# A change to a kernel

A Trainium2 kernel in Tile. Each change is traced through the code before it is run; then its result is given, and at the end why.

## The reference

~~~python
import jax, jax.numpy as jnp
from jax import lax
import numpy as np
D_MODEL = 1024
BATCH = 1
SEQ = 2048
DEPTH = 2
CHUNK = 64
PLE_DIM = 256
N_A = DEPTH // 2
N_B = DEPTH - N_A
POOL_WINDOWS = (2, 4, 8, 16)
N_POOL_GROUPS = len(POOL_WINDOWS)
POOL_GROUP_DIM = D_MODEL // N_POOL_GROUPS
POOL_WMAX = max(POOL_WINDOWS)
SB_HEADS = 16
SB_HEAD_DIM = D_MODEL // SB_HEADS
SB_SCALE = SB_HEAD_DIM ** -0.5
Q_BLOCK = 128
EPS = 1e-6
kernel_name = "yoco_pool_stickbreaking_hybrid"
def rms_norm(x, g):
    xf = x.astype(jnp.float32)
    y = xf * lax.rsqrt(jnp.mean(xf * xf, axis=-1, keepdims=True) + EPS)
    return (y * g.astype(jnp.float32)).astype(x.dtype)
def pool_mixer(h, w_in, w_group, scale, w_out):
    B, S, _ = h.shape
    u, z = jnp.split(h @ w_in, 2, axis=-1)
    u = u.reshape(B, S, N_POOL_GROUPS, POOL_GROUP_DIM)
    uf = u.astype(jnp.float32)
    cs = jnp.cumsum(uf, axis=1)
    cs_ext = jnp.pad(cs, ((0, 0), (POOL_WMAX, 0), (0, 0), (0, 0)))
    pos1 = jnp.arange(1, S + 1)
    means = []
    for g, w in enumerate(POOL_WINDOWS):
        lo = cs_ext[:, POOL_WMAX - w: POOL_WMAX - w + S, g]
        cnt = jnp.minimum(pos1, w).astype(jnp.float32)[None, :, None]
        means.append((cs[:, :, g] - lo) / cnt)
    pooled = (jnp.stack(means, axis=2) - uf).astype(h.dtype)
    mixed = jnp.einsum('bsgc,gcd->bsgd', pooled, w_group).reshape(B, S, D_MODEL) * scale
    return (mixed * jax.nn.silu(z)) @ w_out
def split_heads(t):
    B, S, _ = t.shape
    return t.reshape(B, S, SB_HEADS, SB_HEAD_DIM).transpose(0, 2, 1, 3)
def stick_breaking_attention(q, k, v):
    S = q.shape[2]
    outs = []
    for blk in range(S // Q_BLOCK):
        t0 = blk * Q_BLOCK
        L = t0 + Q_BLOCK
        logits = jnp.einsum('bhtd,bhsd->bhts', q[:, :, t0:L], k[:, :, :L]).astype(jnp.float32) * SB_SCALE
        t_idx = t0 + jnp.arange(Q_BLOCK)[:, None]
        s_idx = jnp.arange(L)[None, :]
        mask = s_idx < t_idx
        log_keep = jnp.where(mask, jax.nn.log_sigmoid(-logits), 0.0)
        later = lax.cumsum(log_keep, axis=log_keep.ndim - 1, reverse=True) - log_keep
        log_a = jax.nn.log_sigmoid(logits) + later
        a = jnp.where(mask, jnp.exp(log_a), 0.0)
        outs.append(jnp.einsum('bhts,bhsd->bhtd', a.astype(v.dtype), v[:, :, :L]))
    return jnp.concatenate(outs, axis=2)
def setup_inputs(seed: int = 0) -> dict:
    key = jax.random.key(seed)
    ks = jax.random.split(key, 20)
    D, C = D_MODEL, POOL_GROUP_DIM
    f32 = jnp.float32
    def nrm(k, shape, fan_in, gain=1.0):
        return jax.random.normal(k, shape, f32) * (gain * fan_in ** -0.5)
    def gain(k, shape):
        return 1.0 + 0.05 * jax.random.normal(k, shape, f32)
    return {
        "x": jax.random.normal(ks[0], (BATCH, SEQ, D), f32),
        "p": jax.random.normal(ks[1], (DEPTH, BATCH, SEQ, PLE_DIM), f32),
        "a_norm": gain(ks[2], (N_A, D)),
        "a_w_in": nrm(ks[3], (N_A, D, 2 * D), D),
        "a_w_group": nrm(ks[4], (N_A, N_POOL_GROUPS, C, C), C),
        "a_scale": gain(ks[5], (N_A, D)),
        "a_w_out": nrm(ks[6], (N_A, D, D), D, 0.5),
        "kv_norm": gain(ks[7], (D,)),
        "w_kv": nrm(ks[8], (D, 2 * D), D),
        "k_norm": gain(ks[9], (SB_HEAD_DIM,)),
        "b_norm": gain(ks[10], (N_B, D)),
        "b_w_in": nrm(ks[11], (N_B, D, 2 * D), D),
        "b_q_norm": gain(ks[12], (N_B, SB_HEAD_DIM)),
        "b_w_out": nrm(ks[13], (N_B, D, D), D, 0.5),
        "ple_w": nrm(ks[14], (DEPTH, PLE_DIM, D), PLE_DIM, 0.5),
        "ple_gate_w": nrm(ks[15], (DEPTH, D, D), D),
    }
def reference(x, p, a_norm, a_w_in, a_w_group, a_scale, a_w_out, kv_norm, w_kv, k_norm,
              b_norm, b_w_in, b_q_norm, b_w_out, ple_w, ple_gate_w):
    B, S, _ = x.shape
    k_sh = v_sh = None
    for i in range(DEPTH):
        if i < N_A:
            h = rms_norm(x, a_norm[i])
            x = x + pool_mixer(h, a_w_in[i], a_w_group[i], a_scale[i], a_w_out[i])
        else:
            j = i - N_A
            if j == 0:
                kv_in = rms_norm(x, kv_norm)
                k_all, v_all = jnp.split(kv_in @ w_kv, 2, axis=-1)
                k_sh = rms_norm(split_heads(k_all), k_norm)
                v_sh = split_heads(v_all)
            h = rms_norm(x, b_norm[j])
            q, z = jnp.split(h @ b_w_in[j], 2, axis=-1)
            q = rms_norm(split_heads(q), b_q_norm[j])
            o = stick_breaking_attention(q, k_sh, v_sh)
            o = o.transpose(0, 2, 1, 3).reshape(B, S, D_MODEL)
            x = x + (o * jax.nn.silu(z)) @ b_w_out[j]
        x = x + (p[i] @ ple_w[i]) * jax.nn.sigmoid(x @ ple_gate_w[i])
    return x
_drawn_inputs = setup_inputs
def setup_inputs(seed=0):
    import zlib
    import numpy as np
    out = dict(_drawn_inputs(seed))
    spreads = {}
    factors = {'a_norm': 3.169,
     'a_scale': 4.426,
     'kv_norm': 6.002,
     'k_norm': 8.0,
     'b_norm': 5.954,
     'b_q_norm': 8.0}
    for name, (base, spread) in spreads.items():
        noise = np.random.default_rng([zlib.crc32(name.encode()), seed]).standard_normal(out[name].shape)
        drawn = base * np.exp(spread * noise) if base else spread * noise
        out[name] = __import__('jax').numpy.asarray(drawn.astype(out[name].dtype))
    for name, factor in factors.items():
        out[name] = (out[name] * factor).astype(out[name].dtype)
    return out
~~~

## The kernel

This version passes the check below.

~~~python
import heapq
from collections import deque
from contextlib import ExitStack
import concourse.bass as bass
import concourse.tile as tile
from concourse import mybir
from concourse._compat import with_exitstack
from concourse.masks import make_identity
F32 = mybir.dt.float32
F32R = mybir.dt.float32r
AF = mybir.ActivationFunctionType
ALU = mybir.AluOpType
AX = mybir.AxisListType
P = 128
D = 1024
S = 2048
KT = D // P
NH = 16
HD = 64
W5 = 512
WB = 256
NSUB = S // W5
EPS = 1e-6
WIN = (2, 4, 8, 16)
HALO = 16
UNITS = 9
LAG_T, LAG_G = 3, 4
def f(ap):
    return ap.bitcast(F32)
@with_exitstack
def trunk_kernel(ctx, tc, x, p, a_norm, wu_t, wz_a, w_group, a_scale, a_w_out, kv_norm, w_kv,
                 k_norm, b_norm, b_w_q, b_w_z, b_q_norm, b_w_out, ple_a, ple_b, gate_a, gate_b, out):
    nc = tc.nc
    V, A, G = nc.vector, nc.scalar, nc.gpsimd
    state = {"solo": True, "boot": True, "hold": False, "turn": 0, "lo": 0}
    class T:
        @staticmethod
        def matmul(*a, **k):
            return held_in_order(nc.tensor.matmul(*a, **k))
        @staticmethod
        def transpose(*a, **k):
            return held_in_order(nc.tensor.transpose(*a, **k))
    def held_in_order(ins):
        return tc.keep_in_program_order(ins) if state["hold"] else ins
    waiting = []
    time = {"now": 0, "seq": 0}
    def after(n, do):
        heapq.heappush(waiting, (time["now"] + n, time["seq"], do))
        time["seq"] += 1
    def store(n, **k):
        after(n, lambda: nc.sync.dma_start(**k))
    def pass_time(n=1):
        time["now"] += n
        while waiting and waiting[0][0] <= time["now"]:
            heapq.heappop(waiting)[2]()
    def timed(gen):
        for _ in gen:
            pass_time()
            yield
    cp = ctx.enter_context(tc.tile_pool(name="cp", bufs=1))
    dram = ctx.enter_context(tc.tile_pool(name="dram", bufs=1, space=bass.MemoryType.DRAM))
    ident = cp.tile([P, P], F32, name="ident")
    make_identity(nc, ident)
    ones = cp.tile([P, 1], F32, name="ones")
    V.memset(ones, 1.0)
    floor = cp.tile([P, W5], F32, name="floor")
    V.memset(floor, 0.0)
    G.affine_select(out=floor[:, W5 - P :], in_=floor[:, W5 - P :], pattern=[[-1, P]], compare_op=ALU.is_gt,
                    fill=1.0, base=0, channel_multiplier=1)
    neghalf = cp.tile([P, 8], F32, name="neghalf")
    V.memset(neghalf, -0.5)
    rcnt = cp.tile([P, 4, HALO], F32, name="rcnt")
    for g, w in enumerate(WIN):
        V.memset(rcnt[:, g, :], 1.0 / w)
        for i in range(w - 1):
            V.memset(rcnt[:, g, i : i + 1], 1.0 / (i + 1))
    g_a = cp.tile([P, KT], F32, name="g_a")
    gains = cp.tile([P, 3 * KT], F32, name="gains")
    g_s, g_b, g_kv = (gains[:, i * KT : (i + 1) * KT] for i in range(3))
    gqk = cp.tile([P, 1], F32, name="gqk")
    gs = cp.tile([P, 2], F32, name="gs")
    halo = [[cp.tile([P, HALO], F32, name=f"halo{o}_{i}") for i in range(2)] for o in range(KT)]
    for o in range(KT):
        V.memset(halo[o][0], 0.0)
    def scratch(name, shape):
        return dram.tile(shape, F32, name=name)
    x2d = [[scratch(f"x2d{s}_{o}", [P, W5]) for o in range(KT)] for s in range(NSUB)]
    zd = [[scratch(f"zd{s}_{o}", [P, W5]) for o in range(KT)] for s in range(NSUB)]
    od = [[scratch(f"od{s}_{o}", [P, 2, W5]) for o in range(KT)] for s in range(NSUB)]
    qd = [[scratch(f"qd{s}_{h}", [2, HD, W5]) for h in range(NH)] for s in range(NSUB)]
    kd = [[scratch(f"kd{s}_{h}", [2, HD, W5]) for h in range(NH)] for s in range(NSUB)]
    vd = [[scratch(f"vd{s}_{b}", [8, P, 4, P]) for b in range(2)] for s in range(NSUB)]
    ve = [[scratch(f"ve{s}_{b}", [4, W5]) for b in range(2)] for s in range(NSUB)]
    pool = ctx.enter_context(tc.tile_pool(name="pool", bufs=2))
    psum = ctx.enter_context(tc.tile_pool(name="psum", bufs=2, space=bass.MemoryType.PSUM))
    def flat(tag, bufs, dt=F32):
        return lambda nm, dt=dt: pool.tile([P, W5], dt, tag=tag, name=nm, bufs=bufs)
    io = flat("io", 4)
    tmp_ = lambda nm: pool.tile([P, HALO + W5], F32, tag="tmp", name=nm, bufs=6)
    tmp = lambda nm: tmp_(nm)[:, 0:W5]
    row = flat("row", 6)
    keyt = flat("kk", 2, F32R)
    valt = flat("vv", 3, F32R)
    qryt = flat("q", 4, F32R)
    ppt = flat("pp", 9)
    pair = lambda nm: pool.tile([P, 2, W5], F32R, tag="act", name=nm, bufs=16)
    t4 = lambda nm: pool.tile([P, 2, W5], F32R, tag="t4", name=nm, bufs=3)
    att = lambda nm: pool.tile([P, 2, W5], F32R, tag="at", name=nm, bufs=3)
    def bank(tag, nm):
        return psum.tile([P, W5], F32, tag=tag, name=nm)
    def dense():
        if not state["solo"]:
            return bank("psd", "psd")
        state["turn"] += 1
        return bank(("psd", "psl", "pso")[state["turn"] % 3], "psd")
    def turned():
        return bank("psa", "pst").rearrange("q (j t) -> q j t", j=4)
    def rsqrt_mean(out_ap, ss, n, tag):
        w = ss.shape[-1]
        ms = pool.tile([P, w], F32, tag=tag + "ms", name="ms")
        G.tensor_scalar(out=ms, in0=ss, scalar1=1.0 / n, scalar2=EPS, op0=ALU.mult, op1=ALU.add)
        G.tensor_tensor(out=out_ap, in0=ms, in1=neghalf[:, 0:w], op=ALU.pow)
    def booted(ins):
        if state["boot"]:
            tc.keep_in_program_order(ins)
    def split(pr, src, lo):
        A.copy(out=pr[:, 0], in_=src)
        lo.tensor_tensor(out=pr[:, 1], in0=src, in1=f(pr[:, 0]), op=ALU.subtract)
    once = {}
    plan = []
    later = []
    wq = {"out": 0, "back": 0, "cap": 1}
    held = deque()
    def put_split(pr, raw, kts, gain):
        if gain is None:
            A.copy(out=pr[:, 0], in_=raw)
            state["lo"] += 1
            (G if state["lo"] % 3 and not state["boot"] else V).tensor_tensor(out=pr[:, 1], in0=raw, in1=f(pr[:, 0]), op=ALU.subtract)
            return
        for i, kt in enumerate(kts):
            g = gain[:, kt : kt + 1]
            booted(A.activation(out=pr[:, 0, i], in_=raw[:, i], func=AF.Identity, scale=g))
            booted(V.scalar_tensor_tensor(out=pr[:, 1, i], in0=raw[:, i], scalar=g, in1=f(pr[:, 0, i]),
                                          op0=ALU.mult, op1=ALU.subtract))
    def unit(key, src, kts, n, gain, keep):
        kk = len(kts)
        pr = pool.tile([P, 2, kk, n], F32R, tag="wpair", name="wpair", bufs=UNITS)
        if key in once:
            nc.sync.dma_start(out=f(pr), in_=once[key])
            return pr, kts
        raw = io("wraw").rearrange("q (k n) -> q k n", k=kk)
        booted(nc.sync.dma_start(out=raw, in_=src[:, kts[0] : kts[-1] + 1]))
        def finish():
            put_split(pr, raw, kts, gain)
            if keep:
                store(70, out=once[key], in_=f(pr))
        if keep:
            once[key] = scratch(f"once{len(once)}", [P, 2, kk, n])
        if state["boot"]:
            later.append(finish)
        else:
            finish()
        return pr, kts
    def pump():
        while wq["out"] < len(plan) and wq["out"] - wq["back"] < wq["cap"]:
            key, src, kts, n, gain, keep = plan[wq["out"]]
            if src is None and (key not in once or wq["out"] < first_chunk):
                return
            held.append(unit(key, src, kts, n, gain, keep))
            wq["out"] += 1
    def take(n):
        pump()
        return [held.popleft() for _ in range(n)]
    def give_back():
        wq["back"] += 1
        pump()
    PAIRS = [(0, 1), (2, 3), (4, 5), (6, 7)]
    def plan_block(nm, src, b, gain=None, keep=False, order=PAIRS):
        for kts in order:
            plan.append(((nm, b, kts), None if src is None else src[b], kts, WB, gain, keep))
    def plan_wide(nm, src, b, gain, keep):
        for kt in range(KT):
            plan.append(((nm, b, kt), src[b], (kt,), W5, gain, keep))
    def plan_kvq(s, b):
        keep = s >= b
        plan_wide("q", b_w_q, b, g_b, keep)
        plan_wide("k", w_kv, b, g_kv, keep)
        plan_wide("v", w_kv, 2 + b, g_kv, keep)
    def plan_group(g):
        plan.append((("wg", g), w_group[g], (0, 1), WB, None, False))
    def plan_post():
        for b in range(4):
            plan_block("bo", b_w_out, b)
        for b in range(4):
            plan_block("bg", gate_b, b)
            plan_block("bl", ple_b, b, order=PAIRS[:1])
    for s in range(NSUB):
        for g in (3, 2, 1, 0):
            if s == 0:
                plan_group(g)
            plan_block("za", wz_a, g, g_a, True)
            plan_block("wf", None, g)
        for b in range(4):
            plan_block("ao", a_w_out, b, keep=True, order=PAIRS[::-1])
        for b in range(4):
            plan_block("ag", gate_a, b, keep=True)
            plan_block("al", ple_a, b, keep=True, order=PAIRS[:1])
        if s:
            plan_kvq(s, 0)
        for b in range(4):
            plan_block("zb", b_w_z, b, g_b, True)
        if not s:
            plan_kvq(s, 0)
        plan_kvq(s, 1)
        if s == 0:
            first_chunk = len(plan)
    for c in range(NSUB):
        plan_post()
    def product(ps, us, acts, c0, back):
        n = len(acts)
        i = 0
        for u, kts in us:
            for e, kt in enumerate(kts):
                hi, lo = (u[:, l, e, c0 : c0 + P] for l in range(2))
                T.matmul(ps, hi, acts[kt][:, 0], start=(i == 0), stop=False)
                yield
                T.matmul(ps, hi, acts[kt][:, 1], start=False, stop=False)
                yield
                i += 1
                T.matmul(ps, lo, acts[kt][:, 0], start=False, stop=(i == n))
                if back and e == len(kts) - 1:
                    give_back()
                yield
    def product2(pss, us, acts):
        n = sum(len(kts) for _, kts in us)
        i = [0, 0]
        for part, back in ((us[:-1], False), (us[-1:], True)):
            for k in range(2):
                for u, kts in part:
                    for e, kt in enumerate(kts):
                        hi, lo = (u[:, l, e, k * P : k * P + P] for l in range(2))
                        T.matmul(pss[k], hi, acts[kt][:, 0], start=(i[k] == 0), stop=False)
                        yield
                        T.matmul(pss[k], hi, acts[kt][:, 1], start=False, stop=False)
                        yield
                        i[k] += 1
                        T.matmul(pss[k], lo, acts[kt][:, 0], start=False, stop=(i[k] == n))
                        yield
        for _ in us:
            give_back()
    maps = {}
    def fold_load(g):
        raws = {}
        for h in range(2):
            for c in range(2):
                raws[c, h] = io("uraw")
                nc.sync.dma_start(out=raws[c, h], in_=wu_t[2 * g + c, :, h * W5 : (h + 1) * W5])
        fold_split(g, raws)
    def fold_split(g, raws):
        parts = maps[g] = {}
        for h in range(2):
            for c in range(2):
                hi, lo = ppt("uh", F32R), ppt("ul", F32R)
                booted(A.copy(out=hi, in_=raws[c, h]))
                booted(V.tensor_tensor(out=lo, in0=raws[c, h], in1=f(hi), op=ALU.subtract))
                parts[c, h] = (hi, lo)
    def fold(g):
        parts = maps.pop(g)
        (wg, _), = take(1)
        for kts in PAIRS:
            ps = dense().rearrange("q (e n) -> q e n", e=2)
            for e, kt in enumerate(kts):
                ks = slice(kt % 4 * P, kt % 4 * P + P)
                for c in range(2):
                    for l, r in ((0, 0), (1, 0), (0, 1)):
                        T.matmul(ps[:, e], parts[c, kt // 4][l][:, ks], wg[:, r, c],
                                 start=(c == 0 and l == r), stop=(c == 1 and r == 1))
                        yield
            pr = pool.tile([P, 2, 2, WB], F32R, tag="wpair", name="wpair", bufs=UNITS)
            for e, kt in enumerate(kts):
                gn = g_a[:, kt : kt + 1]
                booted(A.activation(out=pr[:, 0, e], in_=ps[:, e], func=AF.Identity, scale=gn))
                booted(V.scalar_tensor_tensor(out=pr[:, 1, e], in0=ps[:, e], scalar=gn, in1=f(pr[:, 0, e]),
                                              op0=ALU.mult, op1=ALU.subtract))
            assert plan[wq["out"]][0] == ("wf", g, kts) and wq["out"] - wq["back"] < UNITS
            held.append((pr, kts))
            wq["out"] += 1
            d = once["wf", g, kts] = scratch(f"wf{g}_{kts[0]}", [P, 2, 2, WB])
            store(60, out=d, in_=f(pr))
        give_back()
    def bcast(r, nm):
        ps = turned()
        for j in range(4):
            T.transpose(ps[:, j, :], r[:, j : j + 1].to_broadcast([P, P]), ident)
        rb = pool.tile([P, W5], F32, tag="rb", name="rb" + nm, bufs=2)
        A.copy(out=rb, in_=ps.rearrange("q j t -> q (j t)"))
        return rb
    def token_norm(total, nm):
        ps = turned()
        for j in range(4):
            T.matmul(ps[:, 0, j : j + 1], total[:, j * P : (j + 1) * P], ones, start=True, stop=True)
        return rooted(ps, nm)
    def rooted(ps, nm):
        ss = pool.tile([P, 4], F32, tag="ss" + nm, name="ss")
        A.copy(out=ss, in_=ps[:, 0, 0:4])
        r = pool.tile([P, 4], F32, tag="r" + nm, name="r")
        rsqrt_mean(r, ss, D, nm)
        return r
    def gather_squares(ck, nm, o, src):
        if o == 0:
            ck[nm] = pool.tile([P, W5], F32, tag="acc", name="acc", bufs=1)
            A.activation(out=ck[nm], in_=src, func=AF.Square)
            return
        sq = tmp("sq")
        A.activation(out=sq, in_=src, func=AF.Square)
        G.tensor_tensor(out=ck[nm], in0=ck[nm], in1=sq, op=ALU.add)
    chunk = [{} for _ in range(NSUB)]
    first_x, first_u = [], {}
    def load_first():
        two = [t4("u0") for _ in range(2)]
        for h in range(2):
            for c in range(2):
                first_u[c, h] = f(two[h])[:, c]
                ins = (nc.scalar if c else nc.sync).dma_start(out=first_u[c, h],
                                                             in_=wu_t[6 + c, :, h * W5 : (h + 1) * W5])
                if not c:
                    booted(ins)
            if h == 0:
                pump()
        nc.scalar.dma_start(out=g_a, in_=a_norm)
        for o in range(KT):
            xin = (qryt, ppt, keyt, valt)[(0, 2, 0, 3, 0, 2, 0, 3)[o]]("xin", F32)
            ins = (nc.scalar if o == 1 else nc.sync).dma_start(out=xin, in_=x[o * P : (o + 1) * P, 0:W5])
            if o != 1:
                booted(ins)
            first_x.append(xin)
            if o in (3, 5, 7):
                wq["cap"] += 1
                pump()
        wq["cap"] = UNITS
        pump()
    def cast_first(os):
        for o in os:
            pr = pair("xp")
            booted(A.copy(out=pr[:, 0], in_=first_x[o]))
            booted(V.tensor_tensor(out=pr[:, 1], in0=first_x[o], in1=f(pr[:, 0]), op=ALU.subtract))
            chunk[0].setdefault("x", []).append(pr)
    def square_first(i):
        if i == 0:
            chunk[0]["sums"] = turned()
        sq = tmp("sq")
        booted(A.activation(out=sq, in_=first_x[i], func=AF.Square))
        for j in range(4):
            T.matmul(chunk[0]["sums"][:, 0, j : j + 1], sq[:, j * P : (j + 1) * P], ones,
                     start=(i + j == 0), stop=(i == KT - 1 and j == 3))
    def root_first():
        chunk[0]["r1"] = rooted(chunk[0].pop("sums"), "x")
    def norm_first():
        chunk[0]["rb1"] = bcast(chunk[0].pop("r1"), "x")
    def warm():
        ps = bank("pso", "warm")
        for _ in range(3):
            T.matmul(ps, ident, floor, start=True, stop=True)
    def boot():
        state["hold"] = True
        load_first()
        warm()
        later.pop(0)()
        fold_split(3, first_u)
        run = fold(3)
        def folds(n):
            for _ in range(n):
                next(run, None)
        cast_first(range(4))
        folds(13)
        later.pop(0)()
        cast_first((4, 5))
        later.pop(0)()
        cast_first((6, 7))
        later.pop(0)()
        later.pop(0)()
        folds(36)
        for dst, v in ((g_s, a_scale), (g_b, b_norm), (g_kv, kv_norm), (gs[:, 0:1], k_norm), (gs[:, 1:2], b_q_norm)):
            nc.sync.dma_start(out=dst, in_=v)
        booted(V.scalar_tensor_tensor(out=gqk, in0=gs[:, 1:2], scalar=HD ** -0.5, in1=gs[:, 0:1],
                                      op0=ALU.mult, op1=ALU.mult))
    def prep(s):
        ck = chunk[s]
        ck["x"] = []
        for o in range(KT):
            xin = io("xin")
            nc.sync.dma_start(out=xin, in_=x[o * P : (o + 1) * P, s * W5 : (s + 1) * W5])
            pr = pair("xp")
            split(pr, xin, G)
            ck["x"].append(pr)
            gather_squares(ck, "acc1", o, xin)
            yield
        r = token_norm(ck["acc1"], "x")
        yield
        ck["rb1"] = bcast(r, "x")
        yield
    def silu(ps, rb):
        zr, sg = tmp("zr"), tmp("sg")
        V.tensor_tensor(out=zr, in0=ps, in1=rb, op=ALU.mult)
        A.activation(out=sg, in_=zr, func=AF.Sigmoid)
        G.tensor_tensor(out=zr, in0=zr, in1=sg, op=ALU.mult)
        return zr
    def pooled(s, o, ps, zr):
        ck, g = chunk[s], o // 2
        win = WIN[g]
        ub, us = tmp_("ub"), tmp_("us")
        G.tensor_copy(out=ub[:, 0:HALO], in_=halo[o][s % 2])
        V.tensor_tensor(out=ub[:, HALO:], in0=ps, in1=ck["rb1"], op=ALU.mult)
        G.tensor_copy(out=halo[o][(s + 1) % 2], in_=ub[:, W5 : W5 + HALO])
        cur, lo, sh = ub, 0, 1
        while sh < win:
            lo += sh
            n = HALO + W5 - sh
            V.tensor_tensor(out=us[:, lo:][:, ::-1], in0=cur[:, lo:][:, ::-1], in1=cur[:, lo - sh : n][:, ::-1],
                            op=ALU.add)
            cur, sh = us, sh * 2
        if s == 0:
            t0 = pool.tile([P, HALO], F32, tag="t0", name="t0")
            V.tensor_tensor(out=t0, in0=us[:, HALO : 2 * HALO], in1=rcnt[:, g], op=ALU.mult)
        po = us[:, HALO:]
        V.scalar_tensor_tensor(out=po, in0=po, scalar=1.0 / win, in1=ub[:, HALO:], op0=ALU.mult, op1=ALU.subtract)
        if s == 0:
            V.tensor_tensor(out=po[:, 0:HALO], in0=t0, in1=ub[:, HALO : 2 * HALO], op=ALU.subtract)
        V.scalar_tensor_tensor(out=po, in0=po, scalar=g_s[:, o : o + 1], in1=zr, op0=ALU.mult, op1=ALU.mult)
        pr = pair("mp")
        split(pr, po, G if o > 1 else V)
        ck["m"][o] = pr
    def hooked(gen, hooks):
        for n, _ in enumerate(gen):
            for h in hooks.get(n, ()):
                h()
            yield
    def mixer_first():
        ck = chunk[0]
        ck["m"] = {}
        us = take(4)
        pss = [dense(), dense()]
        yield from product(pss[0], us, ck["x"], 0, 0)
        hooks = {15 + 3 * i: [lambda i=i: square_first(i)] for i in range(3)}
        yield from hooked(product(pss[1], us, ck["x"], P, 1), hooks)
        us = take(4)
        zs = []
        hooks = {3 * i: [lambda i=i: square_first(3 + i)] for i in range(5)}
        hooks[12] += [root_first] + later
        later.clear()
        hooks |= {21: [norm_first], 22: [lambda: zs.extend(silu(ps, ck["rb1"]) for ps in pss)]}
        for k in range(2):
            ps = dense()
            yield from hooked(product(ps, us, ck["x"], k * P, k), {} if k else hooks)
            pooled(0, 6 + k, ps, zs[k])
        state["boot"] = state["hold"] = False
        fold_load(2)
        while later:
            later.pop(0)()
    def mixer(s):
        ck = chunk[s]
        if s == 0:
            yield from mixer_first()
        else:
            ck["m"] = {}
        for g in (3, 2, 1, 0)[s == 0 :]:
            if s == 0:
                yield from fold(g)
            us, zs = take(4), []
            for k in range(2):
                ps = dense()
                yield from product(ps, us, ck["x"], k * P, k)
                zs.append(silu(ps, ck["rb1"]))
            if s == 0 and g:
                fold_load(g - 1)
            us = take(4)
            for k in range(2):
                ps = dense()
                yield from product(ps, us, ck["x"], k * P, k)
                pooled(s, 2 * g + k, ps, zs[k])
    def out_steps(acts, residual):
        res, ahead = [], deque()
        def request(o):
            if o < KT:
                xr = io("xr")
                nc.sync.dma_start(out=xr, in_=residual(o))
                ahead.append(xr)
        request(0)
        request(1)
        for b in range(4):
            us = take(4)
            pss = [dense(), dense()] if b == 0 else []
            if pss:
                yield from product2(pss, us, acts)
            for k in range(2):
                if pss:
                    ps = pss[k]
                else:
                    ps = dense()
                    yield from product(ps, us, acts, k * P, k)
                xr = ahead.popleft()
                request(2 * b + k + 2)
                V.tensor_tensor(out=xr, in0=ps, in1=xr, op=ALU.add)
                pr = pair("x1")
                split(pr, xr, V if k else G)
                res.append(pr)
        return res
    def load_ple(l, c):
        ple = []
        for k in range(2):
            pin = io("pin")
            nc.sync.dma_start(out=pin, in_=p[l, k * P : (k + 1) * P, c * W5 : (c + 1) * W5])
            pr = pair("ple")
            split(pr, pin, V)
            ple.append(pr)
        return ple
    def gate_steps(x1, ple, put, ahead=lambda: None):
        for b in range(4):
            us, ul = take(4), take(1)
            if b == 1:
                ahead()
            pss = [dense(), dense()] if b == 0 else []
            if pss:
                yield from product2(pss, us, x1)
            for k in range(2):
                o = 2 * b + k
                xj = tmp("xj")
                G.tensor_tensor(out=xj, in0=f(x1[o][:, 0]), in1=f(x1[o][:, 1]), op=ALU.add)
                if pss:
                    ps = pss[k]
                else:
                    ps = dense()
                    yield from product(ps, us, x1, k * P, k)
                sg = tmp("sg")
                A.activation(out=sg, in_=ps, func=AF.Sigmoid)
                pl = dense()
                yield from product(pl, ul, ple, k * P, k)
                V.tensor_tensor(out=sg, in0=pl, in1=sg, op=ALU.mult)
                V.tensor_tensor(out=sg, in0=sg, in1=xj, op=ALU.add)
                put(o, sg)
    lag = []
    STEPS = []
    for j in (0, 2):
        STEPS += [(j, kt) for kt in range(4)]
        STEPS += [(j + i, kt + 4 * (1 - i)) for kt in range(4) for i in (1, 0)]
        STEPS += [(j + 1, kt) for kt in range(4, KT)]
    def kvq(s, kind, b):
        ck = chunk[s]
        us = take(KT)
        banks, early = {}, []
        for j, kt in STEPS:
            tk = slice(j * P, (j + 1) * P)
            if kt == 0:
                banks[j] = dense()
            u = us[kt][0]
            for xh, wh in ((0, 0), (1, 0), (0, 1)):
                T.matmul(banks[j], ck["x2"][kt][:, xh, tk], u[:, wh, 0], start=(kt == 0 and xh == wh),
                         stop=(kt == KT - 1 and wh == 1))
                if j == 3 and wh:
                    give_back()
                yield
            if lag and (j, kt) in ((1, 2), (1, 6), (2, 2), (3, 1)):
                lag.pop(0)()
            if kt < KT - 1:
                continue
            done = [(j, banks.pop(j))]
            if "r2" not in ck:
                qs = row("qs")
                A.copy(out=qs, in_=done[0][1])
                early.append((j, qs))
                if j == 0:
                    continue
                ck["r2"] = token_norm(ck["acc2"], "y")
                done = early
            for i, ps in done:
                rj = ck["r2"][:, i : i + 1]
                (valued if kind == "v" else keyed)(s, kind, b, i, ps, rj)
    def valued(s, kind, b, j, ps, rj):
        vr = row("vr")
        A.activation(out=vr, in_=ps, func=AF.Identity, scale=rj)
        vs = tmp("vs")
        before = chunk[s].get("vr") if j else None
        def shift():
            for lo, hi in ((0, 112), (112, P - 1)):
                nc.sync.dma_start(out=vs[lo + 1 : hi + 1], in_=vr[lo:hi])
            if j:
                nc.sync.dma_start(out=vs[0:1], in_=before[P - 1 : P])
            elif s:
                nc.sync.dma_start(out=vs[0:1], in_=ve[s - 1][b][3:4])
            nc.sync.dma_start(out=ve[s][b][j : j + 1], in_=vr[P - 1 : P])
        if not (s or j):
            V.memset(vs[0:1], 0.0)
        chunk[s]["vr"] = vr
        after(12, shift)
        after(40, lambda: differences(s, b, j, vr, vs))
    def differences(s, b, j, vr, vs):
        G.tensor_tensor(out=vs, in0=vs, in1=vr, op=ALU.subtract)
        vs = vs.rearrange("q (h d) -> q h d", d=HD)
        vv = t4("vv").rearrange("q l (h d) -> q (l h d)", d=HD).rearrange("q (h l d) -> q h l d", l=2, d=HD)
        A.copy(out=vv[:, :, 0, :], in_=vs)
        V.tensor_tensor(out=vv[:, :, 1, :], in0=vs, in1=f(vv[:, :, 0, :]), op=ALU.subtract)
        store(16, out=vd[s][b][:, :, j, :].rearrange("h q n -> q h n"),
              in_=f(vv).rearrange("q h e d -> q h (e d)"))
    def keyed(s, kind, b, j, ps, rj):
        qs = row("qs")
        q8 = qs.rearrange("q (h d) -> q h d", d=HD)
        A.activation(out=qs, in_=ps, func=AF.Identity, scale=rj)
        sq = tmp("sqq")
        A.activation(out=sq, in_=qs, func=AF.Square)
        ss = pool.tile([P, 8], F32, tag="ssq", name="ssq")
        V.tensor_reduce(out=ss, in_=sq.rearrange("q (h d) -> q h d", d=HD), op=ALU.add, axis=AX.X)
        rq = pool.tile([P, 8], F32, tag="rq", name="rq")
        rsqrt_mean(rq, ss, HD, "q")
        V.tensor_tensor(out=q8, in0=q8, in1=rq.unsqueeze(2).to_broadcast([P, 8, HD]), op=ALU.mult)
        rows = chunk[s].setdefault((kind, b), [])
        rows.append(qs)
        if j < 3:
            return
        def finish(m):
            pt = turned()
            for i in range(4):
                T.transpose(pt[:, i, :], rows[i][:, m * P : (m + 1) * P], ident)
            pt = pt.rearrange("q j t -> q (j t)")
            hl = t4("hl")
            if kind == "k":
                split(hl, pt, V)
            else:
                A.activation(out=hl[:, 0], in_=pt, func=AF.Identity, scale=gqk)
                V.scalar_tensor_tensor(out=hl[:, 1], in0=pt, scalar=gqk, in1=f(hl[:, 0]),
                                       op0=ALU.mult, op1=ALU.subtract)
            for e in range(2):
                store(18, out=(kd if kind == "k" else qd)[s][8 * b + 2 * m + e].rearrange("l d n -> d l n"),
                      in_=f(hl)[e * HD : (e + 1) * HD])
        for m in range(4):
            lag.append(lambda m=m: finish(m))
    def every(gen, n, side):
        i = 0
        for _ in gen:
            i += 1
            if i % n == 0:
                next(side, None)
            yield
    def put_x2(s):
        ck = chunk[s]
        ck["x2"] = []
        def put(o, t):
            store(12, out=x2d[s][o], in_=t)
            pr = pair("x2")
            split(pr, t, V)
            ck["x2"].append(pr)
            gather_squares(ck, "acc2", o, t)
        return put
    def gate_z(s):
        ck = chunk[s]
        def put(o, zr):
            sg = tmp("sg")
            A.activation(out=sg, in_=zr, func=AF.Sigmoid)
            G.tensor_tensor(out=zr, in0=zr, in1=sg, op=ALU.mult)
            store(20, out=zd[s][o], in_=zr)
        first = []
        if "r2" in ck:
            ck["rb2"] = bcast(ck["r2"], "y")
        else:
            us = take(4)
            pss = [dense(), dense()]
            yield from product2(pss, us, ck["x2"])
            for k in range(2):
                zr = row("zr")
                A.copy(out=zr, in_=pss[k])
                first.append(zr)
            ck["r2"] = token_norm(ck["acc2"], "y")
        for b in range(1 if first else 0, 4):
            us = take(4)
            for k in range(2):
                o = 2 * b + k
                ps = dense()
                for i, _ in enumerate(product(ps, us, ck["x2"], k * P, k)):
                    if first and o == 2 and i == 20:
                        ck["rb2"] = bcast(ck["r2"], "y")
                    if first and o in (2, 3) and i == 21:
                        zr = first[o - 2]
                        V.tensor_tensor(out=zr, in0=zr, in1=ck["rb2"], op=ALU.mult)
                        put(o - 2, zr)
                    yield
                zr = tmp("zr")
                V.tensor_tensor(out=zr, in0=ps, in1=ck["rb2"], op=ALU.mult)
                put(o, zr)
    marks = set()
    def first_part(s):
        ck = chunk[s]
        yield from mixer(s)
        x1 = yield from out_steps(ck["m"], lambda o: x[o * P : (o + 1) * P, s * W5 : (s + 1) * W5])
        ple = load_ple(0, s)
        yield from gate_steps(x1, ple, put_x2(s))
        ck["side"] = prep(s + 1) if s + 1 < NSUB else iter(())
        if not s:
            yield from every(gate_z(s), 48, ck["side"])
        for kind in "qkv":
            yield from every(kvq(s, kind, 0), 48, ck["side"])
        after(60, lambda: marks.add((s, 0)))
        if s:
            yield from every(gate_z(s), 48, ck["side"])
    def second_part(s):
        ck = chunk[s]
        for kind in "qkv":
            if kind == "v" and s + 1 == NSUB:
                load_heads(0, KT)
            yield from every(kvq(s, kind, 1), 96, ck["side"])
        for _ in ck["side"]:
            pass
        after(60, lambda: marks.add((s, 1)))
    heads = {}
    def load_heads(c, n):
        og = heads.setdefault(c, [])
        for h2 in range(len(og), n):
            pr = last.get("pair") if (c, h2) == (NSUB - 1, KT - 1) else None
            if pr is None:
                pr = pair("og")
                nc.sync.dma_start(out=f(pr), in_=od[c][h2])
            og.append(pr)
    def post(c):
        load_heads(c, KT)
        x3 = yield from out_steps(heads[c], lambda o: x2d[c][o])
        ple = load_ple(1, c)
        ahead = (lambda: load_heads(c + 1, 6)) if c + 2 < NSUB else lambda: None
        yield from gate_steps(x3, ple, lambda o, t: store(
            14, out=out[o * P : (o + 1) * P, c * W5 : (c + 1) * W5], in_=t), ahead)
    def stream():
        yield from first_part(0)
        for c in range(NSUB):
            yield from second_part(c)
            if c < NSUB - 1:
                yield from first_part(c + 1)
        for c in range(NSUB - 1):
            yield from post(c)
    kept = []
    def keep(key, src, kts):
        raw = io("kraw").rearrange("q (k n) -> q k n", k=2)
        nc.sync.dma_start(out=raw, in_=src[:, kts[0] : kts[-1] + 1])
        pr = t4("kp").rearrange("q l (k n) -> q l k n", k=2)
        put_split(pr, raw, kts, None)
        d = scratch(f"once{len(once)}", [P, 2, 2, WB])
        store(44, out=d, in_=f(pr))
        once[key] = d
    for b in range(4):
        for kts in PAIRS:
            kept.append((("bo", b, kts), b_w_out[b], kts))
            kept.append((("bg", b, kts), gate_b[b], kts))
        kept.append((("bl", b, PAIRS[0]), ple_b[b], PAIRS[0]))
    def load_q(c, h):
        qa, qb = qryt("qa"), qryt("qb")
        nc.sync.dma_start(out=f(qa), in_=qd[c][h].rearrange("l d n -> (l d) n"))
        left = [0, 1]
        def swap():
            while left:
                l = left.pop()
                A.copy(out=qb[(1 - l) * HD : (2 - l) * HD], in_=qa[l * HD : (l + 1) * HD])
        after(14, swap)
        return qa, qb, swap
    def load_k(kc, h):
        kk = keyt("kk")
        nc.sync.dma_start(out=f(kk), in_=kd[kc][h].rearrange("l d n -> (l d) n"))
        return kk
    def load_v(kc, h):
        vv = valt("vv").rearrange("q (k n) -> q k n", k=4)
        nc.sync.dma_start(out=f(vv), in_=vd[kc][h // 8][h % 8])
        return vv
    def load_ends(c, b):
        en = pool.tile([P, 4, 4], F32, tag="en", name="en")
        for j in range(4):
            nc.sync.dma_start(out=en[:, :, j], in_=ve[c][b][j].rearrange("(m q) -> q m", q=P))
        return en
    last = {}
    ends = {}
    def front(st, j):
        w = (j + 1) * P if st["diag"] else W5
        r0 = W5 - w
        ps = bank("psl", "psl")
        qs = slice(j * P, (j + 1) * P)
        (qa, qb, swap), kk = st["q"], st["k"]
        swap()
        T.matmul(ps[:, :w], qa[:, qs], kk[:, :w], start=True, stop=False)
        T.matmul(ps[:, :w], qb[:, qs], kk[:, :w], start=False, stop=True)
        pp = ppt("pp")
        A.activation(out=pp[:, r0:], in_=ps[:, :w], func=AF.Sigmoid, scale=-1.0)
        def scan():
            least = floor[:, r0:][:, ::-1] if st["diag"] else floor[:, 0:1].to_broadcast([P, w])
            V.tensor_tensor_scan(out=pp[:, r0:][:, ::-1], data0=pp[:, r0:][:, ::-1], data1=least,
                                 initial=1.0 if st["diag"] else st["carry"][j], op0=ALU.mult, op1=ALU.max)
            st["carry"][j] = pp[:, r0 : r0 + 1]
            st["a"].append((pp, r0))
        return scan
    def turn(st, kt):
        j0 = kt if st["diag"] else 0
        pt = bank("psa", "psa")
        for j in range(j0, 4):
            pp, r0 = st["a"][j]
            T.transpose(pt[:, j * P : (j + 1) * P], pp[:, r0 + kt * P : r0 + (kt + 1) * P], ident)
        at = att("at")
        cs = slice(j0 * P, W5)
        A.copy(out=at[:, 0, cs], in_=pt[:, cs])
        st["at"][kt] = at
        return lambda: V.tensor_tensor(out=at[:, 1, cs], in0=pt[:, cs], in1=f(at[:, 0, cs]), op=ALU.subtract)
    def gather(st, kt):
        cs = slice((kt if st["diag"] else 0) * P, W5)
        if st["diag"] and kt == 0:
            st["o"].append(bank("pso", "pso"))
        if st["last"] and kt == 1 and st["h"] % 2:
            st["zt"] = io("zt")
            nc.sync.dma_start(out=st["zt"], in_=zd[st["c"]][st["h"] // 2])
        po, at, vv = st["o"][0], st["at"].pop(kt), st["v"]
        T.matmul(po[:, cs], vv[:, kt, :], at[:, 0, cs], start=(st["diag"] and kt == 0), stop=False)
        T.matmul(po[:, cs], vv[:, kt, :], at[:, 1, cs], start=False, stop=(st["last"] and kt == 3))
        if st["last"] and kt == 3:
            half, os, c, h2 = st["h"] % 2, st["os"], st["c"], st["h"] // 2
            mine, other = slice(half * HD, (half + 1) * HD), slice((1 - half) * HD, (2 - half) * HD)
            A.copy(out=os[mine], in_=po[other])
            V.tensor_tensor(out=os[mine], in0=po[mine], in1=os[mine], op=ALU.add)
            if half:
                gated(c, h2, os, st["zt"])
    def gated(c, h2, os, zt):
        for j in range(4):
            js = slice(j * P, (j + 1) * P)
            A.activation(out=os[:, js], in_=os[:, js], func=AF.Identity, bias=ends[c, h2 // 4][:, h2 % 4, j : j + 1])
        G.tensor_tensor(out=os, in0=os, in1=zt, op=ALU.mult)
        pr = t4("op")
        split(pr, os, G)
        if (c, h2) == (NSUB - 1, KT - 1):
            last["pair"] = pr
        else:
            store(20, out=od[c][h2], in_=f(pr))
    slots = [(c, h, kc) for c in range(NSUB) for h in range(NH) for kc in range(c, -1, -1)]
    active, head = {}, {}
    run = timed(stream())
    def until(mark):
        while mark not in marks:
            next(run)
    def begin(i):
        c, h, kc = slots[i]
        until((c, h // 8))
        if kc == c:
            if h % 8 == 0:
                ends[c, h // 8] = load_ends(c, h // 8)
            os = head["os"] if h % 2 else pool.tile([P, W5], F32, tag="os", name="os", bufs=2)
            head.clear()
            head.update(q=load_q(c, h), carry=[None] * 4, o=[], os=os)
        active[i] = dict(head, c=c, h=h, k=load_k(kc, h), diag=kc == c, last=kc == 0, a=[], at={})
    def begin_v(i):
        c, h, kc = slots[i]
        active[i]["v"] = load_v(kc, h)
    def rate(i):
        c = slots[min(i, len(slots) - 1)][0]
        parts = 66 + (0, 0, -8, -5.5)[c]
        return (parts * 24.0) / (64 * (c + 1) - (5 if c < NSUB - 1 else 0))
    boot()
    until((0, 0))
    state["solo"], state["hold"] = False, True
    begin(0)
    for _ in range(44):
        next(run)
    owed = 0.0
    count = 0
    def fill(share):
        nonlocal owed, count
        owed += share
        while owed >= 1.0:
            next(run, None)
            owed -= 1.0
            count += 1
            if count % 54 == 0 and kept and (1, 1) in marks:
                keep(*kept.pop(0))
    for n in range(2 * len(slots) + LAG_G + 1):
        i, j = divmod(n, 2)
        i2, j2 = divmod(n - LAG_T, 2)
        i3, j3 = divmod(n - LAG_G, 2)
        both = lambda h: (2 * h, 2 * h + 1)
        if 0 <= i3 < len(slots):
            for kt in both(j3):
                gather(active[i3], kt)
            if j3:
                active.pop(i3)
        lows = [turn(active[i2], kt) for kt in both(j2)] if 0 <= i2 < len(slots) else []
        scans = []
        if i < len(slots):
            if j == 0 and i + 1 < len(slots):
                begin(i + 1)
            elif j == 0:
                load_heads(NSUB - 1, 6)
            scans = [front(active[i], jj) for jj in both(j)]
        if j2 == 1 and -1 <= i2 < len(slots) - 1:
            begin_v(i2 + 1)
        for do in lows + scans:
            do()
        fill(2 * rate(i))
    for _ in run:
        pass
    pass_time(100)
    load_heads(NSUB - 1, KT)
    state["solo"], state["hold"] = True, False
    for _ in timed(post(NSUB - 1)):
        pass
    pass_time(100)
    assert not kept and wq["out"] == len(plan)
_OUTS = [((1024, 2048), 'float32')]
def _laid_out(inputs):
    import numpy as np
    def blocks(w, n):
        k, cols = w.shape
        return w.reshape(k // 128, 128, cols // n, n).transpose(2, 1, 0, 3)
    def column(v):
        return v.reshape(-1, 128).T
    a = {k: np.asarray(v) for k, v in inputs.items()}
    a_in, b_in = a["a_w_in"][0], a["b_w_in"][0]
    group = a["a_w_group"][0]
    return {
        "x": a["x"][0].T,
        "p": a["p"][:, 0].transpose(0, 2, 1),
        "a_norm": column(a["a_norm"][0]),
        "wu_t": a_in[:, :1024].T.reshape(8, 128, 1024),
        "wz_a": blocks(a_in[:, 1024:], 256),
        "a_w_group": np.concatenate([blocks(g, 256) for g in group]),
        "a_scale": column(a["a_scale"][0]),
        "a_w_out": blocks(a["a_w_out"][0], 256),
        "kv_norm": column(a["kv_norm"]),
        "w_kv": blocks(a["w_kv"], 512),
        "k_norm": column(np.tile(a["k_norm"], 2)),
        "b_norm": column(a["b_norm"][0]),
        "b_w_q": blocks(b_in[:, :1024], 512),
        "b_w_z": blocks(b_in[:, 1024:], 256),
        "b_q_norm": column(np.tile(a["b_q_norm"][0], 2)),
        "b_w_out": blocks(a["b_w_out"][0], 256),
        "ple_a": blocks(a["ple_w"][0], 256),
        "ple_b": blocks(a["ple_w"][1], 256),
        "gate_a": blocks(a["ple_gate_w"][0], 256),
        "gate_b": blocks(a["ple_gate_w"][1], 256),
    }
def kernel(**inputs):
    import numpy as _np
    import concourse.bacc as _bacc
    import concourse.tile as _tile
    from concourse import mybir as _mybir
    from concourse.bass_utils import run_bass_kernel_spmd as _run
    nc = _bacc.Bacc("TRN2", target_bir_lowering=False, num_devices=1)
    arrays, args = {}, []
    for name, a in _laid_out(inputs).items():
        a = _np.ascontiguousarray(a)
        arrays[f"in_{name}_dram"] = a
        args.append(nc.dram_tensor(f"in_{name}_dram", a.shape, _mybir.dt.from_np(a.dtype), kind="ExternalInput").ap())
    for i, (shape, dtype) in enumerate(_OUTS):
        dt = _mybir.dt.from_np(_np.dtype(dtype))
        args.append(nc.dram_tensor(f"out_{i}_dram", shape, dt, kind="ExternalOutput").ap())
    with _tile.TileContext(nc, schedule_with_timeline_sim=True) as tc:
        trunk_kernel(tc, *args)
    r = _run(nc, [arrays], core_ids=[0])
    got = tuple(r.results[0][f"out_{i}_dram"] for i in range(len(_OUTS)))
    return _np.ascontiguousarray(got[0].T)[None]
~~~

## The check

Each version is built for the chip and then run in the instruction-level simulator with its race detector on. The run must end, and the outputs must be finite and agree with the reference within bounds. A version can fail by a data race, a semaphore race, a deadlock, NaN or inf, wrong values, a read of memory that it has not written, or a refusal by the build. The simulator fills memory that was never written with NaN and refuses most reads of bytes that still belong to an earlier tile. Tile gives a tile its slot at its first write; tiles of one tag take their slots in the order in which the code first writes them, while other ready work may be reordered; a deadlock over slots is found when the kernel is built. The race detector takes semaphore waits and drains, with what follows from them, as order. Queue order serves between TensorE's matmuls and transposes, except in the row-tile case below; on another engine it does not order a compute instruction's write after an earlier compute instruction's read, whatever the distance. It also counts as data races, when nothing orders them, two engines on one PSUM bank and 32-partition quadrant, reads included; two matmuls from different row tiles of one tiling mode into one bank and quadrant; and two Pool instructions in which different Q7 cores both read or both write the same 16 partitions, the cores being counted from each operand's start partition. A wait on an engine's compute instruction covers its earlier compute instructions. Most reads of SBUF or PSUM bytes last written under another tensor's name are refused, padding included.

## Change 1, to the kernel above

~~~diff
--- before.py
+++ after.py
@@ -32,7 +32,7 @@
                  k_norm, b_norm, b_w_q, b_w_z, b_q_norm, b_w_out, ple_a, ple_b, gate_a, gate_b, out):
     nc = tc.nc
     V, A, G = nc.vector, nc.scalar, nc.gpsimd
-    state = {"solo": True, "boot": True, "hold": False, "turn": 0, "lo": 0}
+    state = {"solo": True, "boot": True, "hold": False, "turn": 0, "lo": 0, "since": 0, "until": 0, "next": 0}
     class T:
         @staticmethod
         def matmul(*a, **k):
@@ -559,8 +559,10 @@
                 if j == 3 and wh:
                     give_back()
                 yield
-            if lag and (j, kt) in ((1, 2), (1, 6), (2, 2), (3, 1)):
-                lag.pop(0)()
+            calm = state["solo"] or 7 <= state["since"] <= state["until"] - 3
+            if lag and calm and time["now"] >= max(state["next"], lag[0][0]):
+                lag.pop(0)[1]()
+                state["next"] = time["now"] + 9
             if kt < KT - 1:
                 continue
             done = [(j, banks.pop(j))]
@@ -572,6 +574,9 @@
                     continue
                 ck["r2"] = token_norm(ck["acc2"], "y")
                 done = early
+            if kind == "v" and j == 3:
+                while lag:
+                    lag.pop(0)[1]()
             for i, ps in done:
                 rj = ck["r2"][:, i : i + 1]
                 (valued if kind == "v" else keyed)(s, kind, b, i, ps, rj)
@@ -632,7 +637,7 @@
                 store(18, out=(kd if kind == "k" else qd)[s][8 * b + 2 * m + e].rearrange("l d n -> d l n"),
                       in_=f(hl)[e * HD : (e + 1) * HD])
         for m in range(4):
-            lag.append(lambda m=m: finish(m))
+            lag.append((time["now"] + 28, lambda m=m: finish(m)))
     def every(gen, n, side):
         i = 0
         for _ in gen:
@@ -863,7 +868,9 @@
     def fill(share):
         nonlocal owed, count
         owed += share
+        state["since"], state["until"] = 0, int(owed)
         while owed >= 1.0:
+            state["since"] += 1
             next(run, None)
             owed -= 1.0
             count += 1
~~~

### Trace

1. Hunks in order.
 - `state` gains `since`, `until`, `next` (Python integers).
 - In `kvq`, the fixed pop points (1,2), (1,6), (2,2), (3,1) become a test made at every step: `calm`, the due time, and nine ticks of spacing. It moves when `finish(m)` is emitted: `psa` banks, `t4` tiles, releases of `row` tiles.
 - A flush of `lag` is added at `kind == "v" and j == 3`.
 - `lag` entries become `(time["now"] + 28, closure)`.
 - `fill` sets `since`/`until` and counts `since` upward.
 No shape, tag, buffer count or DRAM tensor changes.

2. Python level. Both pops take `[1]`, the test reads `lag[0][0]`, and the only append makes a pair. The dictionary key `"until"` does not shadow the function `until`. The first `kvq` runs with `solo` true, so the zeros in `since` and `until` are harmless there. Closed.

3. What a late pop would cost. `row` has 6 slots. `keyed` keeps four `qs` tiles per kind, and each `finish(m)` reads all four, so none is free before the fourth finish. The next kind writes rows 0 and 1 into the other two slots; when that kind is k, row 2, at step (2,7), needs the four finishes. `STEPS` puts (2,7) as the 28th step of 32. At three yields a step it is at T+84, where T is the tick of `keyed(j=3)`.
 If a finish came after the next kind's first matmul, at T+96, a cycle would close. That matmul needs a `psd` bank (2), the bank waits for row 2's evacuation, that waits for the finish, and under `hold` its transposes sit behind that matmul on TensorE. Question: can `calm` delay the fourth finish that far?

4. The test runs before `if kt < KT - 1`, so a pop at T+84 still precedes row 2. The due time is T+28; checks fall every 3 ticks, so the first useful check is T+30. In solo, pops are at T+30, 39, 48, 57. Closed for `first_part(0)`.

5. Stream position. `until((0,0))` leaves when the 60-tick mark fires, 60 yields into `second_part(0)`; 44 more give Y=104 at the first fill. During those 44 nexts `since=until=0`, so `calm` is false. q ends at next 97, and its first useful check is 127. The first fill is nexts 105..157 (`int(53.69)`=53), window since 7..50: 127, 136, 145, 154 (since 50) all pop. Row 2 is at 181. Closed.

6. Is `until` ever run later with `calm` false, since `since == until` after a fill? A chunk is 288 + 384 + 192 + 240 + 288 + 192 = 1584 yields. Fills give 1718.24, 1648.39 and 1429.22 over c=0,1,2, so Y is about 1822, 3470, 4899 at their ends.
 The marks (1,0), (2,0), (3,0) fall near 1452, 3036, 4620, and the second-half marks at 348, 1932, 3516, 5100. The latter are asked for halfway through each c, at about 850 for (0,1) and 5602 for (3,1). All are met beforehand, so `until` advances nothing. Closed.

7. c=0 and c=1 in general. For c=1, `until` is 25 or 26, window 7..22 or 23. Any check phase gives two pops nine apart per window (7/16, 8/17, 9/18). If T+30 falls just past a window, the first pop is at T+39, then T+48, T+63 or T+66, and T+72 or T+75. That is below 84. c=0 has windows of over 40 ticks with a gap of about a dozen, so it also ends in time.
 Crossing from c=0 to c=1: k of `second_part(1)` is due at 1807; 1807 and 1816 pop in the last c=0 fill, 1831 and 1840 in the first c=1 fill. Closed.

8. c=2: 2·rate = 14.888, so fills of 14 or 15, window 7..11 or 7..12. Every phase has a check in each window, so one pop per fill, gaps of 12 or 15. T+30 just after a window waits at most 9 ticks: T+39, 54, 69, 84. The last coincides with the test that precedes row 2's write. It is tight, but it holds, and even a slip would stay ahead of T+96.

9. c=3: 2·rate = 11.34, fills of 11 or 12, window 7..8 or 7..9. An 11-fill can miss altogether, because checks are three apart; generic gaps could reach 21, and four pops could overrun T+96. The actual numbers decide.
 Only `second_part(3)` runs a kvq there. Its q is yields 4753..4848, so `keyed` runs at next 4849, still in c=2. The first useful check is 4879.
 - The fill 4871..4884: 4879 is since 9 of 14, pop.
 - 4885..4899: 4891 is since 7, pop.
 - c=3 starts with 0.847 owed, so 12: 4900..4911, 4906 is since 7, pop.
 - Then 11: 4912..4922, 4918 is since 7, pop.
 Row 2 is at 4933. Closed with 15 ticks in hand.

10. k of the same part: `keyed` at 4945, checks from 4975. Fill ends 4967, 4979, 4990, 5001, 5013, 5024. Pops at 4975 (since 8 of 12), 4987 (8 of 11), a miss in 4991..5001, 5008 (7 of 12), 5020 (7 of 11). v's third row is at 5029. Closed.

11. The flush. It runs before `valued` at j=3, when all v matmuls are already emitted, so it would not meet the cycle of step 3; in the traced windows it finds `lag` empty. Were it to emit four finishes, the fourth `hl` would wait for a `t4` slot (3). That slot is freed by a store to DRAM which needs no later TensorE work.

12. Spaced pops and `t4`: `hl` tiles at t, t+9, t+18 with `store(18)`; the store of the first is queued by t+18, before the fourth at t+27. `op`, `vv` and `kp` tiles share the tag, but as long as `kvq` calls run their releases too are stores.

13. Data visibility: could `load_k` or `load_q` be emitted before the stores to `kd` and `qd`? The `marks` fire 60 ticks after v ends; the flush bounds every finish by v's end, and the store follows at 18. The writes come first in program order, and Tile tracks the tile dependence.

14. PSUM and races: `turned()` still takes a whole `psa` tile, and two live tiles never share a bank. Attention's `lows` and `scans` are emitted before `fill`, so both earlier `psa` tiles have their readers in the program when a finish asks for one. The 32×32 row-tile question does not arise: the transposes contract 128 partitions. The Trainium skill's warning on bank × quadrant collisions is met by the semaphores Tile places. Arithmetic is untouched.

15. Weighing. The riskiest point is the fourth finish against the third `row` tile of the next kind. Narrow c=2 and c=3 windows could starve it, but it comes at T+84 at the latest in c=2 (`lag` test ahead of `keyed`), and at 4918 against 4933 where c=3 takes over. `while lag: lag.pop(0)[1]()` closes the v case. What remains is slot pressure with no cycle. The forecast is a pass.

Verdict before the run: it passes the check (chance of passing: 85 in 100).

### Result

The version passed the check. It also gave the right result on a Trainium2 chip.

## Why change 1 passed

A near version produced NaN or inf:

~~~text
NonfiniteError: kd3_8_349 has 65536 nan elements, 100%
~~~

From that version to this one:

~~~diff
--- before.py
+++ after.py
@@ -560,5 +560,5 @@
                     give_back()
                 yield
-            calm = state["solo"] or 8 <= state["since"] <= state["until"] - 4
+            calm = state["solo"] or 7 <= state["since"] <= state["until"] - 3
             if lag and calm and time["now"] >= max(state["next"], lag[0][0]):
                 lag.pop(0)[1]()
@@ -575,4 +575,7 @@
                 ck["r2"] = token_norm(ck["acc2"], "y")
                 done = early
+            if kind == "v" and j == 3:
+                while lag:
+                    lag.pop(0)[1]()
             for i, ps in done:
                 rj = ck["r2"][:, i : i + 1]
~~~

The easiest place to break is `second_part(3)`, whose `kvq` calls are the last that can empty `lag`, and where attention fills are 11 or 12 ticks from next 4900 on. With `7 <= state["since"] <= state["until"] - 3`, the four k finishes pop at nexts 4975, 4987, 5008 and 5020, before v ends at 5040. Any left over would be emitted by `while lag:` at v's j=3, and their stores come 18 ticks later, before the mark at 60.

In the near version, `8 <= state["since"] <= state["until"] - 4` is empty for an 11-tick fill and admits only 8 in a 12-tick fill. By recount, q's first three finishes pop at 4879, 4894 and 4975; the check at 4942 has `since` 9 in a 12-tick fill and does not pop. Then 5009 is no check (checks fall every three ticks), and the following 12-tick fill reaches 8 at 5043, after v. q's fourth closure and all four k closures behind it therefore stay in `lag`, and nothing stores `kd[3][8]`, which is k's m=0, e=0. The mark fires regardless, and `load_k` reads memory never written. That is the 100% NaN in `kd3_8_349`.

The rule comes from the code: a delayed emission needs a later caller, and the last `kvq` has none. The wider window already empties `lag` here; the flush guarantees it.

The trace in hindsight. The forecast was right. Step 10 decided it: its four k pops recount exactly, and step 13 names the flush as the bound on every finish.

Step 3's "a cycle would close" needs k's finishes to be emitted: in the near version q's third finish, which also reads all four rows, comes at 4975, after v's first matmul at 4945 (the fourth is never emitted), yet that version built and ran to a NaN. There k's finishes are never emitted, so k's rows 0 and 1 have no reader after `keyed`, and that frees the `row` slot. Step 8's reserve before T+96 leaned on the same claim. The trace put the danger of lateness in a slot cycle; the failure seen was a finish never emitted, touched only in steps 11 and 13.

The result settles the doubts about `t4` and `row` pressure for this version. A flush that finds entries is not run in the windows traced.

To carry over. When queued work is emitted only under a timing window inside a loop, count the openings in the narrowest window up to the last loop that can empty the queue, and check that an unconditional drain precedes the readiness mark.
